# Fetch the last 128 rows of b two batches at a time into a `single` buffer, regroup columns as 6+6+4+1, and redistribute the last batch's products

A Trainium2 kernel in Tile, reviewed for correctness before it was run.

## The reference

~~~python
import numpy as np
def setup_inputs():
    B, N = 8, 2176
    return {
        "a": np.random.randn(B, N, N).astype(np.float32),
        "b": np.random.randn(B, N, N).astype(np.float32),
    }
def reference(a, b):
    prod = np.matmul(a, b)
    traces = np.diagonal(prod, axis1=1, axis2=2).sum(axis=-1)
    return traces.astype(np.float32)
import numpy as _np_drawn
_drawn = setup_inputs
def setup_inputs():
    _np_drawn.random.seed(228853995)
    return _drawn()
~~~

## The kernel before

This version passed the check below.

~~~python
from contextlib import ExitStack
import concourse.bass as bass
import concourse.tile as tile
from concourse import mybir
from concourse._compat import with_exitstack
class Counted:
    def __init__(self, nc, name):
        self.sem, self.count = nc.alloc_semaphore(name), 0
    def by(self, ins, n=1):
        ins.then_inc(self.sem, n)
        self.count += n
        return self.count
@with_exitstack
def tile_matmul_trace_kernel(
    ctx: ExitStack,
    tc: tile.TileContext,
    a: bass.AP,
    b: bass.AP,
    out: bass.AP,
):
    nc = tc.nc
    P = 128
    BATCH, N, N2 = a.shape
    assert N == N2 and N % P == 0
    NT = N // P
    SIX, FIVE = 6, 5
    TWICE = 2 * SIX
    assert TWICE + FIVE == NT
    LAST = BATCH - 1
    bf16 = mybir.dt.bfloat16
    f32 = mybir.dt.float32
    MUL, ADD = mybir.AluOpType.mult, mybir.AluOpType.add
    SLOTS = 3
    HALF = 8 * P
    const = ctx.enter_context(tc.tile_pool(name="const", bufs=1))
    big = ctx.enter_context(tc.tile_pool(name="big", bufs=1))
    psum = ctx.enter_context(tc.tile_pool(name="psum", bufs=1, space=bass.MemoryType.PSUM))
    at = big.tile([P, NT, N], bf16, tag="at")
    a_six = big.tile([P, TWICE, N], bf16, tag="a_six")
    b_six = big.tile([P, TWICE, N], bf16, tag="b_six")
    five = big.tile([P, FIVE, N], bf16, tag="five")
    identity32 = const.tile([P, P], f32, tag="identity32")
    identity16 = const.tile([P, P], bf16, tag="identity16")
    ones = const.tile([P, 1], f32, tag="ones")
    sums = const.tile([P, 2 * LAST], f32, tag="sums")
    late = const.tile([P, 8], f32, tag="late")
    diagonal = const.tile([P, P], bf16, tag="diagonal")
    result = const.tile([P, BATCH], f32, tag="result")
    slots = [psum.tile([P, 8, P], f32, tag=f"aT{k}", name=f"aT{k}") for k in range(SLOTS)]
    trace_ps = psum.tile([P, P], f32, tag="trace")
    total = psum.tile([1, 2 * LAST + 8], f32, tag="total")
    groups = [(0, SIX), (SIX * P, SIX), (TWICE * P, FIVE)]
    def tiles_of(rows, start, m):
        words = rows.bitcast(f32)
        dst = at[:, :, start:start + P * m].rearrange("q v (p r) -> q v p r", r=m)
        pairs, singles = [], []
        for first, bm in groups:
            v = first // P
            if bm % 2 == 0:
                for t in range(bm // 2):
                    pairs.append((v + 2 * t, first // 2 + t, bm // 2))
            else:
                singles += [(v + r, first + r, bm) for r in range(bm)]
        for v, c0, step in pairs:
            yield (
                [(f32, r, words[:, r, c0:c0 + step * (P - 1) + 1:step]) for r in range(m)],
                dst[:, v:v + 2, :, :],
                lambda ps: ps[:, 0:m, :].bitcast(bf16).rearrange("q r (p s) -> q s p r", s=2),
            )
        each = 16 // m
        for at0 in range(0, len(singles), each):
            some = singles[at0:at0 + each]
            yield (
                [
                    (bf16, n * m + r, rows[:, r, c0:c0 + step * (P - 1) + 1:step])
                    for n, (_, c0, step) in enumerate(some) for r in range(m)
                ],
                dst[:, some[0][0]:some[0][0] + len(some), :, :],
                lambda ps, k=len(some): ps.bitcast(bf16).rearrange("q a b -> q (a b)")[
                    :, 0:k * m * P
                ].rearrange("q (n r p) -> q n p r", r=m, p=P),
            )
    six_tiles = [
        t for g in range(2)
        for t in tiles_of(a_six[:, g * SIX:(g + 1) * SIX, :], g * SIX * P, SIX)
    ]
    five_tiles = list(tiles_of(five, TWICE * P, FIVE))
    tiles = five_tiles + six_tiles
    EACH, HEAD = len(tiles), len(five_tiles)
    SECOND = HEAD + len(six_tiles) // 2
    on_vector = [n for n in range(EACH) if n % 4 == 3]
    on_scalar = [n for n in range(EACH) if n % 4 != 3]
    def flat(t):
        return t.rearrange("p r k -> p (r k)")
    def six(src):
        return src[0:TWICE * P, :].rearrange("(g p r) k -> p g (r k)", g=2, r=SIX)
    def rows_of(src, start, m, r0, r1):
        return src[start:start + P * m, :].rearrange("(p r) k -> p (r k)", r=m)[:, r0 * N:r1 * N]
    by_twos = "p (g r) k -> p g (r k)"
    def last_b(v):
        if v < TWICE:
            return b_six[:, v, :]
        return five[:, v - TWICE, :]
    class Piece:
        def __init__(self, v0, v1, lo=0, hi=N, parts=((0, P),)):
            self.v0, self.v1, self.lo, self.hi, self.parts = v0, v1, lo, hi, parts
            t, base = (b_six, 0) if v0 < TWICE else (five, TWICE)
            start, m = next((s, m) for s, m in groups if s <= v0 * P < s + m * P)
            r0, r1 = v0 - start // P, v1 - start // P
            assert r1 <= m and (v1 - v0 == 1 or (lo, hi) == (0, N))
            self.dst = flat(t[:, v0 - base:v1 - base, :])[:, lo:hi + (v1 - v0 - 1) * N]
            src = b[LAST, start:start + P * m, :].rearrange("(p r) k -> p (r k)", r=m)
            self.src = src[:, r0 * N + lo:(r1 - 1) * N + hi]
    pieces = [
        Piece(0, 3), Piece(3, 6), Piece(6, 9), Piece(9, 12), Piece(12, 14),
        Piece(14, 15, parts=((0, 8), (8, 120), (120, P))), Piece(15, 16),
        Piece(16, 17, 4 * P, N), Piece(16, 17, P, 4 * P), Piece(16, 17, 0, P),
    ]
    shares = [
        (0, N, 0), (0, N, 0), (0, N, 0), (0, N, 0), (0, 0, 6), (0, N, 0), (HALF, N, 2),
        (4 * P, 8 * P, 0), (0, 0, 0), (0, 0, 0),
    ]
    words, middle = flat(b_six[:, 0:2, :].bitcast(f32)), N // 2
    nc.scalar.dma_start(out=words, in_=rows_of(a[0], TWICE * P, FIVE, 0, 1))
    nc.scalar.copy(out=five[:, 0, :middle], in_=words[:, :middle])
    nc.vector.tensor_copy(out=five[:, 0, middle:], in_=words[:, middle:])
    with tc.tile_critical(no_gpsimd_drain=True) as section:
        def counted(name):
            return Counted(nc, name)
        d_a6, d_a5, d_b6, d_b5 = (counted(f"load_{x}") for x in ("a6", "a5", "b6", "b5"))
        d_half = [counted(f"half{g}") for g in range(2)]
        d_late = [counted(f"late{n}") for n in range(len(pieces))]
        zeros, ready = counted("zeros"), counted("ready")
        moved, made = nc.alloc_semaphore("moved"), nc.alloc_semaphore("made")
        free = [nc.alloc_semaphore(f"free{k}") for k in range(SLOTS)]
        scalar_done, vector_done = counted("scalar_done"), counted("vector_done")
        product, early, added = counted("product"), counted("early"), counted("added")
        parts, summed, resulted = counted("parts"), counted("summed"), counted("resulted")
        stored, idle = counted("stored"), nc.alloc_semaphore("idle")
        gp = nc.gpsimd
        arrivals = []
        def fetch(count, dst, src, opens=0):
            reached = count.by(gp.dma_start(out=dst, in_=src), 16)
            if opens:
                arrivals.append((count.sem, reached, opens))
        for n in range(BATCH):
            if n == 0:
                fetch(d_a5, flat(five[:, 1:FIVE, :]), rows_of(a[0], TWICE * P, FIVE, 1, FIVE), 1)
            else:
                gp.wait_ge(product.sem, 2 * n - 1)
                fetch(d_a5, flat(five), rows_of(a[n], TWICE * P, FIVE, 0, FIVE), 1)
                gp.wait_ge(made, EACH * n)
            if n < LAST:
                fetch(d_a6, a_six.rearrange(by_twos, g=2), six(a[n]), 2)
            else:
                for g in range(2):
                    fetch(
                        d_half[g], flat(a_six[:, g * SIX:(g + 1) * SIX, :]),
                        rows_of(a[n], g * SIX * P, SIX, 0, SIX), 1,
                    )
            if n == 0:
                tc.wait_critical_data_deps()
                gp.wait_ge(zeros.sem, 2)
                for t in (identity32, identity16):
                    ready.by(gp.affine_select(
                        out=t, in_=t, compare_op=mybir.AluOpType.not_equal, fill=1.0, base=0,
                        pattern=[[-1, P]], channel_multiplier=1,
                    ))
            if n < LAST:
                gp.wait_ge(made, EACH * n + HEAD)
                fetch(d_b5, flat(five), rows_of(b[n], TWICE * P, FIVE, 0, FIVE))
                if n:
                    gp.wait_ge(product.sem, 2 * n)
                fetch(d_b6, b_six.rearrange(by_twos, g=2), six(b[n]))
                continue
            gp.wait_ge(product.sem, 2 * n)
            for k, piece in enumerate(pieces):
                if piece.v0 == TWICE:
                    gp.wait_ge(made, EACH * n + HEAD)
                for p0, p1 in piece.parts:
                    fetch(d_late[k], piece.dst[p0:p1], piece.src[p0:p1])
        for _ in range(20):
            gp.sem_inc(idle)
        gp.drain()
        sp = nc.sync
        for sem, reached, opens in arrivals:
            sp.wait_ge(sem, reached)
            sp.sem_inc(moved, opens)
        pe = nc.tensor
        pe.wait_ge(ready.sem, 3)
        for k in range(SLOTS):
            pe.sem_inc(free[k])
        with pe.Fori(0, BATCH):
            for n, (moves, _, _) in enumerate(tiles):
                if n in (0, HEAD, SECOND):
                    pe.wait_ge(moved, 1).then_inc(moved, -1)
                ps = slots[n % SLOTS]
                pe.wait_ge(free[n % SLOTS], 1).then_inc(free[n % SLOTS], -1)
                for dtype, place, src in moves:
                    if dtype == f32:
                        last = pe.transpose(ps[:, place, :], src, identity32)
                    else:
                        ps16 = ps.bitcast(bf16).rearrange("q a b -> q (a b)")
                        last = pe.transpose(ps16[:, place * P:(place + 1) * P], src, identity16)
                last.then_inc(made, 1)
        pe.wait_ge(product.sem, 2 * LAST)
        early.by(pe.matmul(total[:, 0:2 * LAST], ones, sums, start=True, stop=True))
        pe.wait_ge(scalar_done.sem, BATCH)
        pe.wait_ge(vector_done.sem, BATCH)
        work = []
        for k, (piece, (lo, hi, more)) in enumerate(zip(pieces, shares)):
            mine = []
            for v in range(piece.v0, piece.v1):
                row = last_b(v)
                for c in range(piece.lo, piece.hi, P):
                    if not lo <= c < hi:
                        mine.append((k, at[:, v, c:c + P], row[:, c:c + P]))
            work += mine
            if more:
                x = at[:, piece.v1 - 1, :]
                work += [(k, x[:, 0:P], x[:, 0:4 * P])] * more
        waited, real = -1, [w for w in work if w[2].shape[-1] == P]
        for w in work:
            k, x, y = w
            if k != waited:
                pe.wait_ge(d_late[k].sem, d_late[k].count)
                waited = k
            if y.shape[-1] == P:
                ins = pe.matmul(trace_ps, x, y, start=w is real[0], stop=w is real[-1])
            else:
                pe.matmul(slots[0][:, 0:4, :], x, y, start=True, stop=True)
        added.by(ins)
        act = nc.scalar
        for n in range(BATCH):
            for t in on_scalar:
                _, dst, view = tiles[t]
                if t == on_scalar[0] and n:
                    act.wait_ge(product.sem, 2 * n)
                act.wait_ge(made, EACH * n + t + 1)
                ins = act.copy(out=dst, in_=view(slots[t % SLOTS]))
                if t != on_scalar[-1]:
                    ins.then_inc(free[t % SLOTS], 1)
                else:
                    scalar_done.by(ins)
        dve = nc.vector
        ready.by(dve.memset(ones, 1.0))
        for t in (identity32, identity16):
            zeros.by(dve.memset(t, 0.0))
        def multiply_reduce(x, y, acc, out=None):
            return dve.tensor_tensor_reduce(
                out=x if out is None else out, in0=x, in1=y, scale=1.0, scalar=0.0,
                op0=MUL, op1=ADD, accum_out=acc,
            )
        for n in range(BATCH):
            for t in on_vector:
                _, dst, view = tiles[t]
                if t == on_vector[0] and n:
                    dve.wait_ge(product.sem, 2 * n)
                dve.wait_ge(made, EACH * n + t + 1)
                ins = dve.tensor_copy(out=dst, in_=view(slots[t % SLOTS]))
                if t != on_vector[-1]:
                    ins.then_inc(free[t % SLOTS], 1)
                else:
                    vector_done.by(ins)
            dve.wait_ge(vector_done.sem, n + 1).then_inc(free[on_vector[-1] % SLOTS], 1)
            dve.wait_ge(scalar_done.sem, n + 1).then_inc(free[on_scalar[-1] % SLOTS], 1)
            if n == LAST:
                continue
            for k, (load, t, v0) in enumerate(((d_b5, five, TWICE), (d_b6, b_six, 0))):
                dve.wait_ge(load.sem, 16 * (n + 1))
                product.by(multiply_reduce(
                    flat(at[:, v0:v0 + t.shape[1], :]), flat(t), sums[:, 2 * n + k:2 * n + k + 1],
                ))
        dve.wait_ge(early.sem, 1)
        dve.reduce_sum(
            out=result[:1, 0:LAST],
            in_=total[:, 0:2 * LAST].rearrange("o (b n) -> o b n", n=2),
            axis=mybir.AxisListType.X,
        )
        cols = 0
        for k, (piece, (lo, hi, _)) in enumerate(zip(pieces, shares)):
            if hi > lo:
                dve.wait_ge(d_late[k].sem, d_late[k].count)
                t, base = (b_six, 0) if piece.v0 < TWICE else (five, TWICE)
                if piece.v1 - piece.v0 > 1:
                    x = flat(at[:, piece.v0:piece.v1, :])
                    y = flat(t[:, piece.v0 - base:piece.v1 - base, :])
                else:
                    x, y = at[:, piece.v0, lo:hi], last_b(piece.v0)[:, lo:hi]
                parts.by(multiply_reduce(x, y, late[:, cols:cols + 1]))
                cols += 1
        dve.wait_ge(added.sem, 1)
        parts.by(multiply_reduce(identity32, trace_ps, late[:, cols:cols + 1], out=diagonal))
        cols += 1
        pe.wait_ge(parts.sem, cols)
        summed.by(pe.matmul(
            total[:, 2 * LAST:2 * LAST + cols], ones, late[:, :cols], start=True, stop=True,
        ))
        dve.wait_ge(summed.sem, 1)
        resulted.by(dve.reduce_sum(
            out=result[:1, LAST:], in_=total[:, 2 * LAST:2 * LAST + cols],
            axis=mybir.AxisListType.X,
        ))
        sp.wait_ge(resulted.sem, 1)
        stored.by(sp.dma_start(
            out=out.rearrange("(a b) -> a b", a=1), in_=result[:1, :],
        ), 16)
    landed = gp.to_reg(16)
    awaited = gp.wait_ge(stored.sem, landed).then_inc(stored.sem, 1)
    tc.add_manual_dep(
        awaited.ins, section.name,
        mybir.DependencyInfo(mybir.DependencyClass.NoSync, mybir.DependencyReason.DATA),
    )
_INS = ['a', 'b']
_OUTS = [((8,), 'float32')]
def kernel(**inputs):
    import numpy as _np
    import concourse.bacc as _bacc
    import concourse.tile as _tile
    from concourse import mybir as _mybir
    from concourse.bass_utils import run_bass_kernel_spmd as _run
    nc = _bacc.Bacc("TRN2", target_bir_lowering=False, num_devices=1)
    arrays, args = {}, []
    for name in _INS:
        a = _np.ascontiguousarray(inputs[name])
        if a.dtype.kind in "iu":
            a = a.astype(_np.int64)
        arrays[f"in_{name}_dram"] = a
        args.append(nc.dram_tensor(f"in_{name}_dram", a.shape, _mybir.dt.from_np(a.dtype), kind="ExternalInput").ap())
    for i, (shape, dtype) in enumerate(_OUTS):
        dt = _mybir.dt.from_np(_np.dtype(dtype))
        args.append(nc.dram_tensor(f"out_{i}_dram", shape, dt, kind="ExternalOutput").ap())
    with _tile.TileContext(nc) as tc:
        tile_matmul_trace_kernel(tc, *args)
    r = _run(nc, [arrays], core_ids=[0])
    got = tuple(r.results[0][f"out_{i}_dram"] for i in range(len(_OUTS)))
    return got[0]
~~~

## The change

The change splits the five-row group of `b` into a group of four and a single 128-row block. That block is fetched for two batches in one DMA into `single`, so the last batch finds its final rows already on chip and its tail of late loads gets shorter. Each earlier batch now contributes three partial sums instead of two. The last batch's pieces, vector shares and idle matmuls that keep the tensor engine busy are rebalanced to match.

~~~diff
--- before.py
+++ after.py
@@ -22,12 +22,13 @@
     P = 128
     BATCH, N, N2 = a.shape
     assert N == N2 and N % P == 0
     NT = N // P
-    SIX, FIVE = 6, 5
+    SIX, FIVE, FOUR = 6, 5, 4
     TWICE = 2 * SIX
     assert TWICE + FIVE == NT
     LAST = BATCH - 1
+    assert FOUR + 1 == FIVE and LAST % 2
     bf16 = mybir.dt.bfloat16
     f32 = mybir.dt.float32
     MUL, ADD = mybir.AluOpType.mult, mybir.AluOpType.add
     SLOTS = 3
@@ -38,19 +39,20 @@
     at = big.tile([P, NT, N], bf16, tag="at")
     a_six = big.tile([P, TWICE, N], bf16, tag="a_six")
     b_six = big.tile([P, TWICE, N], bf16, tag="b_six")
     five = big.tile([P, FIVE, N], bf16, tag="five")
+    single = big.tile([P, 2, N], bf16, tag="single")
     identity32 = const.tile([P, P], f32, tag="identity32")
     identity16 = const.tile([P, P], bf16, tag="identity16")
     ones = const.tile([P, 1], f32, tag="ones")
-    sums = const.tile([P, 2 * LAST], f32, tag="sums")
-    late = const.tile([P, 8], f32, tag="late")
+    sums = const.tile([P, 3 * LAST], f32, tag="sums")
+    late = const.tile([P, 10], f32, tag="late")
     diagonal = const.tile([P, P], bf16, tag="diagonal")
     result = const.tile([P, BATCH], f32, tag="result")
     slots = [psum.tile([P, 8, P], f32, tag=f"aT{k}", name=f"aT{k}") for k in range(SLOTS)]
     trace_ps = psum.tile([P, P], f32, tag="trace")
-    total = psum.tile([1, 2 * LAST + 8], f32, tag="total")
-    groups = [(0, SIX), (SIX * P, SIX), (TWICE * P, FIVE)]
+    total = psum.tile([1, 3 * LAST + 10], f32, tag="total")
+    groups = [(0, SIX), (SIX * P, SIX), (TWICE * P, FOUR), ((TWICE + FOUR) * P, 1)]
     def tiles_of(rows, start, m):
         words = rows.bitcast(f32)
         dst = at[:, :, start:start + P * m].rearrange("q v (p r) -> q v p r", r=m)
         pairs, singles = [], []
@@ -100,8 +102,10 @@
     def last_b(v):
         if v < TWICE:
             return b_six[:, v, :]
         return five[:, v - TWICE, :]
+    def ends_of(n):
+        return b[n:n + 2, (NT - 1) * P:, :].rearrange("g p k -> p g k")
     class Piece:
         def __init__(self, v0, v1, lo=0, hi=N, parts=((0, P),)):
             self.v0, self.v1, self.lo, self.hi, self.parts = v0, v1, lo, hi, parts
             t, base = (b_six, 0) if v0 < TWICE else (five, TWICE)
@@ -111,24 +115,24 @@
             self.dst = flat(t[:, v0 - base:v1 - base, :])[:, lo:hi + (v1 - v0 - 1) * N]
             src = b[LAST, start:start + P * m, :].rearrange("(p r) k -> p (r k)", r=m)
             self.src = src[:, r0 * N + lo:(r1 - 1) * N + hi]
     pieces = [
-        Piece(0, 3), Piece(3, 6), Piece(6, 9), Piece(9, 12), Piece(12, 14),
-        Piece(14, 15, parts=((0, 8), (8, 120), (120, P))), Piece(15, 16),
-        Piece(16, 17, 4 * P, N), Piece(16, 17, P, 4 * P), Piece(16, 17, 0, P),
+        Piece(0, 3), Piece(3, 6), Piece(6, 9), Piece(9, 12), Piece(12, 14), Piece(14, 15),
+        Piece(15, 16, 4 * P, N), Piece(15, 16, P, 4 * P), Piece(15, 16, 0, P),
     ]
     shares = [
-        (0, N, 0), (0, N, 0), (0, N, 0), (0, N, 0), (0, 0, 6), (0, N, 0), (HALF, N, 2),
-        (4 * P, 8 * P, 0), (0, 0, 0), (0, 0, 0),
+        (0, 3, 0, N), (3, 6, 0, N), (6, 9, 0, N), (9, 12, 0, N), (13, 14, 0, N), (14, 15, HALF, N),
+        (15, 16, 4 * P, 8 * P), None, None,
     ]
+    idles = [0, 0, 0, 0, 2, 2, 0, 0, 0]
     words, middle = flat(b_six[:, 0:2, :].bitcast(f32)), N // 2
     nc.scalar.dma_start(out=words, in_=rows_of(a[0], TWICE * P, FIVE, 0, 1))
     nc.scalar.copy(out=five[:, 0, :middle], in_=words[:, :middle])
     nc.vector.tensor_copy(out=five[:, 0, middle:], in_=words[:, middle:])
     with tc.tile_critical(no_gpsimd_drain=True) as section:
         def counted(name):
             return Counted(nc, name)
-        d_a6, d_a5, d_b6, d_b5 = (counted(f"load_{x}") for x in ("a6", "a5", "b6", "b5"))
+        d_a6, d_a5, d_b6, d_b4, d_b1 = (counted(f"load_{x}") for x in ("a6", "a5", "b6", "b4", "b1"))
         d_half = [counted(f"half{g}") for g in range(2)]
         d_late = [counted(f"late{n}") for n in range(len(pieces))]
         zeros, ready = counted("zeros"), counted("ready")
         moved, made = nc.alloc_semaphore("moved"), nc.alloc_semaphore("made")
@@ -146,9 +150,9 @@
         for n in range(BATCH):
             if n == 0:
                 fetch(d_a5, flat(five[:, 1:FIVE, :]), rows_of(a[0], TWICE * P, FIVE, 1, FIVE), 1)
             else:
-                gp.wait_ge(product.sem, 2 * n - 1)
+                gp.wait_ge(product.sem, 3 * n - 2)
                 fetch(d_a5, flat(five), rows_of(a[n], TWICE * P, FIVE, 0, FIVE), 1)
                 gp.wait_ge(made, EACH * n)
             if n < LAST:
                 fetch(d_a6, a_six.rearrange(by_twos, g=2), six(a[n]), 2)
@@ -167,14 +171,16 @@
                         pattern=[[-1, P]], channel_multiplier=1,
                     ))
             if n < LAST:
                 gp.wait_ge(made, EACH * n + HEAD)
-                fetch(d_b5, flat(five), rows_of(b[n], TWICE * P, FIVE, 0, FIVE))
+                fetch(d_b4, flat(five[:, 0:FOUR, :]), rows_of(b[n], TWICE * P, FOUR, 0, FOUR))
                 if n:
-                    gp.wait_ge(product.sem, 2 * n)
+                    gp.wait_ge(product.sem, 3 * n)
+                if n % 2 == 0:
+                    fetch(d_b1, single, ends_of(n))
                 fetch(d_b6, b_six.rearrange(by_twos, g=2), six(b[n]))
                 continue
-            gp.wait_ge(product.sem, 2 * n)
+            gp.wait_ge(product.sem, 3 * n)
             for k, piece in enumerate(pieces):
                 if piece.v0 == TWICE:
                     gp.wait_ge(made, EACH * n + HEAD)
                 for p0, p1 in piece.parts:
@@ -202,21 +208,19 @@
                     else:
                         ps16 = ps.bitcast(bf16).rearrange("q a b -> q (a b)")
                         last = pe.transpose(ps16[:, place * P:(place + 1) * P], src, identity16)
                 last.then_inc(made, 1)
-        pe.wait_ge(product.sem, 2 * LAST)
-        early.by(pe.matmul(total[:, 0:2 * LAST], ones, sums, start=True, stop=True))
+        pe.wait_ge(product.sem, 3 * LAST)
+        early.by(pe.matmul(total[:, 0:3 * LAST], ones, sums, start=True, stop=True))
         pe.wait_ge(scalar_done.sem, BATCH)
         pe.wait_ge(vector_done.sem, BATCH)
         work = []
-        for k, (piece, (lo, hi, more)) in enumerate(zip(pieces, shares)):
-            mine = []
+        for k, (piece, share, more) in enumerate(zip(pieces, shares, idles)):
+            v0, v1, lo, hi = share or (0, 0, 0, 0)
             for v in range(piece.v0, piece.v1):
-                row = last_b(v)
                 for c in range(piece.lo, piece.hi, P):
-                    if not lo <= c < hi:
-                        mine.append((k, at[:, v, c:c + P], row[:, c:c + P]))
-            work += mine
+                    if not (v0 <= v < v1 and lo <= c < hi):
+                        work.append((k, at[:, v, c:c + P], last_b(v)[:, c:c + P]))
             if more:
                 x = at[:, piece.v1 - 1, :]
                 work += [(k, x[:, 0:P], x[:, 0:4 * P])] * more
         waited, real = -1, [w for w in work if w[2].shape[-1] == P]
@@ -234,9 +238,9 @@
         for n in range(BATCH):
             for t in on_scalar:
                 _, dst, view = tiles[t]
                 if t == on_scalar[0] and n:
-                    act.wait_ge(product.sem, 2 * n)
+                    act.wait_ge(product.sem, 3 * n)
                 act.wait_ge(made, EACH * n + t + 1)
                 ins = act.copy(out=dst, in_=view(slots[t % SLOTS]))
                 if t != on_scalar[-1]:
                     ins.then_inc(free[t % SLOTS], 1)
@@ -254,9 +258,9 @@
         for n in range(BATCH):
             for t in on_vector:
                 _, dst, view = tiles[t]
                 if t == on_vector[0] and n:
-                    dve.wait_ge(product.sem, 2 * n)
+                    dve.wait_ge(product.sem, 3 * n)
                 dve.wait_ge(made, EACH * n + t + 1)
                 ins = dve.tensor_copy(out=dst, in_=view(slots[t % SLOTS]))
                 if t != on_vector[-1]:
                     ins.then_inc(free[t % SLOTS], 1)
@@ -265,41 +269,48 @@
             dve.wait_ge(vector_done.sem, n + 1).then_inc(free[on_vector[-1] % SLOTS], 1)
             dve.wait_ge(scalar_done.sem, n + 1).then_inc(free[on_scalar[-1] % SLOTS], 1)
             if n == LAST:
                 continue
-            for k, (load, t, v0) in enumerate(((d_b5, five, TWICE), (d_b6, b_six, 0))):
-                dve.wait_ge(load.sem, 16 * (n + 1))
+            for k, (load, full, t, v0) in enumerate((
+                (d_b4, n + 1, five[:, 0:FOUR, :], TWICE),
+                (d_b1, n // 2 + 1, single[:, n % 2:n % 2 + 1, :], NT - 1),
+                (d_b6, n + 1, b_six, 0),
+            )):
+                dve.wait_ge(load.sem, 16 * full)
                 product.by(multiply_reduce(
-                    flat(at[:, v0:v0 + t.shape[1], :]), flat(t), sums[:, 2 * n + k:2 * n + k + 1],
+                    flat(at[:, v0:v0 + t.shape[1], :]), flat(t), sums[:, 3 * n + k:3 * n + k + 1],
                 ))
         dve.wait_ge(early.sem, 1)
         dve.reduce_sum(
             out=result[:1, 0:LAST],
-            in_=total[:, 0:2 * LAST].rearrange("o (b n) -> o b n", n=2),
+            in_=total[:, 0:3 * LAST].rearrange("o (b n) -> o b n", n=3),
             axis=mybir.AxisListType.X,
         )
-        cols = 0
-        for k, (piece, (lo, hi, _)) in enumerate(zip(pieces, shares)):
-            if hi > lo:
+        dve.wait_ge(d_b1.sem, d_b1.count)
+        parts.by(multiply_reduce(at[:, NT - 1, :], single[:, LAST % 2, :], late[:, 0:1]))
+        cols = 1
+        for k, share in enumerate(shares):
+            if share:
+                v0, v1, lo, hi = share
                 dve.wait_ge(d_late[k].sem, d_late[k].count)
-                t, base = (b_six, 0) if piece.v0 < TWICE else (five, TWICE)
-                if piece.v1 - piece.v0 > 1:
-                    x = flat(at[:, piece.v0:piece.v1, :])
-                    y = flat(t[:, piece.v0 - base:piece.v1 - base, :])
+                t, base = (b_six, 0) if v0 < TWICE else (five, TWICE)
+                if v1 - v0 > 1:
+                    x = flat(at[:, v0:v1, :])
+                    y = flat(t[:, v0 - base:v1 - base, :])
                 else:
-                    x, y = at[:, piece.v0, lo:hi], last_b(piece.v0)[:, lo:hi]
+                    x, y = at[:, v0, lo:hi], last_b(v0)[:, lo:hi]
                 parts.by(multiply_reduce(x, y, late[:, cols:cols + 1]))
                 cols += 1
         dve.wait_ge(added.sem, 1)
         parts.by(multiply_reduce(identity32, trace_ps, late[:, cols:cols + 1], out=diagonal))
         cols += 1
         pe.wait_ge(parts.sem, cols)
         summed.by(pe.matmul(
-            total[:, 2 * LAST:2 * LAST + cols], ones, late[:, :cols], start=True, stop=True,
+            total[:, 3 * LAST:3 * LAST + cols], ones, late[:, :cols], start=True, stop=True,
         ))
         dve.wait_ge(summed.sem, 1)
         resulted.by(dve.reduce_sum(
-            out=result[:1, LAST:], in_=total[:, 2 * LAST:2 * LAST + cols],
+            out=result[:1, LAST:], in_=total[:, 3 * LAST:3 * LAST + cols],
             axis=mybir.AxisListType.X,
         ))
         sp.wait_ge(resulted.sem, 1)
         stored.by(sp.dma_start(
~~~

## The check

The check is the build for the chip, then a run in the instruction-level simulator with its race detector on. The run must end, and the outputs must be finite and agree with the reference within bounds. The ways it can end:

A. it passes
B. a data race: two accesses to the same memory (SBUF, PSUM or DRAM) that nothing orders
C. a semaphore race: a wait that different increments can meet, or an increment or clear that is not ordered with a wait and can change what the wait sees
D. deadlock or hang: instructions wait on each other for ever, whether the build finds the cycle, the simulator stops, or the run times out
E. NaN or inf turns up in an output or on the way
F. wrong values: finite, but they differ from the reference by more than the check allows
G. a read of memory that was never written or still holds another tile's data, or an access out of bounds
H. the build refuses the kernel: no space, an operand or instruction that the hardware rules do not allow, or a check of the builder such as low-precision accumulation
I. the chip stops the program with an error

## The review, before the run

**Last batch, `at` shared by PE and DVE (riskiest).** `multiply_reduce` defaults to `out=x`, so every vector share overwrites its part of `at` in place. Whatever PE reads in the tail must therefore be disjoint from the shares.
- Real blocks: the test `not (v0 <= v < v1 and lo <= c < hi)` keeps them disjoint. PE takes v=12, v=14 columns 0:1024, and v=15 outside 512:1024. DVE takes v=0..11, 13, the rest of 14 and 15, and 16 from `single`. Each block is counted once.
- Idle blocks do not go through that test. They use `x = at[:, piece.v1 - 1, :]` and read `x[:, 0:P]` and `x[:, 0:4 * P]`.
  - k=5: the idles read `at[:, 14, 0:512]` and the share writes 1024:2176. Disjoint.
  - k=4: `Piece(12, 14)` gives row 13, and `idles[4]` is 2, so PE reads `at[:, 13, 0:512]`. The new share `(13, 14, 0, N)` makes DVE write `at[:, 13, 0:2176]`. These overlap.
- Ordering at k=4: PE passes `scalar_done`, `vector_done` and `d_late[4]`. DVE passes `early`, `d_b1` and `d_late[0..4]`. `early` is signalled before PE's tail matmuls. `added` is waited on only after all the shares, and `parts` only after all of PE's work. Both engines are released by the same `d_late[4]`, and nothing orders the idle reads against the in-place write.
- The old code had share `(0, 0, 6)` at that piece, so row 13 was never written there. Its other idles read `at[:, 15, 0:512]` while DVE wrote from `HALF` up.
- The idle result lands in `slots[0]` and is never used, so the answer would be unharmed. The race detector still sees an unordered read and write of SBUF.

**`single`.** It is refilled at n=2, 4, 6 after `gp.wait_ge(product.sem, 3 * n)`, so both earlier readers are done. Waits are 16, 16, 32, 32, 48, 48, 64. The final wait is `d_b1.count` = 64, and n=6 loads b[6:8], so `LAST % 2` = 1 is correct.

**`five`.** a[n] waits for `3 * n - 2`, which is the first product of batch n-1. b4 waits for `made` at `EACH * n + HEAD`. Row 4 keeps a's data and is not read as b. Safe.

**`b_six`.** The wait on `3 * n` covers the third product of the previous batch. Safe.

**Tile counts.** There are now eight pairs and one single per row group. Each group has 9 tiles, so HEAD is 9, SECOND 18 and EACH 27.
- The last vector tile is 23 and the last scalar tile is 26, so both now use slot 2.
- DVE releases 23 through `vector_done` before it waits for `scalar_done`, so PE can fill 26. There is no deadlock.
- `free[2]` never has two pending increments. Each slot has 9 takes and 9 releases per batch.

**`moved`.** Three per batch against PE waits at tiles 0, 9 and 18. Matches.

**Layout.** For the four-group, word column 768+t with step 2 yields columns 1536+4j+2t and the next one. That matches b rows 1536+4p+r. The single block has step 1 from 2048. Correct.

**Sums.** There are 21 columns, all written. `late` uses 1+7+1 = 9 of 10, `parts` reaches 9, and `total` has 31 columns in one bank.

**Space.** The big tiles take 208,896 bytes per partition and const about 1.2 KiB, roughly 205 KiB in all. The Trainium skill's SBUF page gives about 208 KiB usable, so it fits narrowly. PSUM is 6+1+1 banks, all eight.

**Numerics.** bf16 products with fp32 accumulators, as before.

**Least trusted place:** `idles[4] = 2` beside share `(13, 14, 0, N)`.

A 4%, B 90%, C 1%, D 1%, E 0.5%, F 1%, G 0.5%, H 2%, I 0%.

Forecast: B.

## The result

The version failed with a data race.

~~~text
RaceCondition: Single-core race (core 0)
WRITE(at_64) without proper synchronization with prior op READ(at_64) which is PE instruction #1244, but this WRITE is only synchronized with PE instructions through #1225.
Prior Instruction I-439 :  PE Matmult out=[dt.float32@aT0_76_set:[[1024, 128], [1, 512]]] in=[dt.bfloat16@at_64_set+28288:[[36992, 128], [1, 512]], dt.bfloat16@at_64_set+28288:[[36992, 128], [1, 128]]] start_tensor_calc=True stop_tensor_calc=True tile_size=(128, 128) tile_position=(0, 0) 
Current Instruction I-987 : DVE TENSOR_TENSOR_REDUCE wait:S[late4]>=16 out=[dt.bfloat16@at_64_set+28288:[[36992, 128], [1, 2176]], dt.float32@late_73_set+5:[[10, 128], [1, 1]]] in=[dt.bfloat16@at_64_set+28288:[[36992, 128], [1, 2176]], dt.bfloat16@five_67_set+2176:[[10880, 128], [1, 2176]], 0, 1] isa_opcode=174 verify=True op_name=TENSOR_TENSOR_REDUCE rd1_en=True subdim=0 shape=CustomDveShape.TTSS imm2=0.0 row=1 perf_max=0 stateful=False 
Prior Instruction Traceback:
Current Instruction Traceback:
~~~

## The repair

A later version passed the same check. Against the failing version:

~~~diff
--- before.py
+++ after.py
@@ -221,7 +221,7 @@
                     if not (v0 <= v < v1 and lo <= c < hi):
                         work.append((k, at[:, v, c:c + P], last_b(v)[:, c:c + P]))
             if more:
-                x = at[:, piece.v1 - 1, :]
+                x = at[:, piece.v0, :]
                 work += [(k, x[:, 0:P], x[:, 0:4 * P])] * more
         waited, real = -1, [w for w in work if w[2].shape[-1] == P]
         for w in work:
~~~

## Why

**The fault.** The idle matmuls added to the tail read a row of `at` that a vector share now overwrites in place, and nothing orders the two. The lines that meet are:
- `x = at[:, piece.v1 - 1, :]` with `work += [(k, x[:, 0:P], x[:, 0:4 * P])] * more`, which was already there;
- `idles`, whose entry at k=4 is 2;
- the new share `(13, 14, 0, N)` at k=4;
- `out=x if out is None else out` in `multiply_reduce`, which makes the share write its first input.

**The arithmetic.** Piece k=4 is `Piece(12, 14)`, so `piece.v1 - 1` is 13. Row 13 starts at element 13 × 2176 = 28288 of `at` in each partition. The tool prints that offset for both inputs of the matmul, which are 128 and 512 elements wide, and for the vector instruction's output, which is 2176 wide. The matmul writes 512 columns of `aT0`, the target of the idle branch `slots[0][:, 0:4, :]`. The vector instruction waits on `late4`. It reads `five` at 2176, row 1, which is v=13, and accumulates into `late` column 5. Column 0 belongs to `single` and columns 1 to 4 to shares 0 to 3, so column 5 is share 4.

**The missing order.** In the tail, before share 4, the vector engine waits on PE only through `early`, which PE signals before its tail matmuls. Its next wait on PE, `dve.wait_ge(added.sem, 1)`, stands after all the shares. PE waits on `parts` only after its tail. Both engines are released by the same load, `d_late[4]`.

**The instruction numbers.** Shares 0 to 3 cover their pieces whole, so PE's tail starts at k=4 with 17 blocks of row 12 and then two idles. That is 19 matmuls after `early`. The message gives #1244 against a synchronised #1225, a gap of 19. This fits #1225 being the `early` matmul and #1244 the second idle, if the numbering counts matmuls and not waits. The message does not say what it counts.

**Before the change.** The share at `Piece(12, 14)` was `(0, 0, 6)`, so in the tail the vector engine wrote neither row. The six idles there also read row 13, but without a competing writer. The change moved row 13 to the vector engine and left the row chosen for the idles as it was.

**The repair.** It is one line, `x = at[:, piece.v0, :]`. At k=4 the idles now read row 12, which no share writes. The last writes to row 12 are the batch's copies, which PE has awaited through `scalar_done` and `vector_done`. At k=5 the piece has a single row, so `v0` equals `v1 - 1`. There the idles still read row 14, columns 0 to 511, while the share writes from 1024. No other piece has idles.

The line removes the overlap itself, so it is a cure and does not merely silence the check. The repair has no other line. The later version passed, so `single`, the regrouping, the counts and the space needed no change to pass.

**Not settled.** No output of the failing version is shown. No run of other cures, such as a separate `out` for the share or no idles at k=4, is shown.

## On a chip

By the code, the output would probably be unharmed: the idle products go to `slots[0]`, which nothing reads afterwards, and PE does not write `at`, so the share's own sum is unaffected. The overlap itself is real, since the Trainium skill's page "Trainium Architecture — The Big Picture" says engines run in parallel and synchronise only through semaphores, so the idles could read half-overwritten data. No run on a chip is shown.

## The review in hindsight

The review was right and named the place: `idles[4] = 2` beside share `(13, 14, 0, N)`. The deciding step was to test the idle reads separately from the real blocks, because "Idle blocks do not go through that test". It then worked out `piece.v1 - 1` as 13 and set columns 0:512 against the 0:2176 that the in-place `multiply_reduce` writes.

It also closed the ordering by listing the tail waits of PE and the vector engine that could have ordered the idles and the share. The tool confirms it: the write waits on `late4` and is synchronised with PE only up to a point before the idle. Comparing with the old share `(0, 0, 6)` showed why the same idle expression had been harmless before. The review's other counts raised no false alarm, and the repaired version passed without touching any of them.

## What to carry to other kernels

When work on a shared buffer moves from one engine to another, list again every reader of the moved region, including dummy reads whose results are thrown away. A test that keeps the real work disjoint does not protect reads added outside it. Check whether an instruction writes one of its inputs in place, because handing it a block then adds a writer as well as a reader. Two engines released by the same load are not ordered with each other by that load.
